# A change to a kernel

A Trainium2 kernel in Tile for eight cores. Each change is traced through the code before it is run; then its result is given, and at the end why.

## The inputs

From the reference program:

~~~python
D_MODEL = 1024
BATCH = 1
SEQ = 1024
DEPTH = 1
N_META = 16
ROPE_THETA = 10000.0
EPS = 1e-6
BLOCK_Q = 128
MLA_HEADS = 8
MLA_Q_RANK = 256
MLA_KV_RANK = 128
MLA_NOPE_DIM = 64
MLA_ROPE_DIM = 32
MLA_QK_DIM = MLA_NOPE_DIM + MLA_ROPE_DIM
MLA_V_DIM = 64
DSA_HEADS = 8
DSA_HEAD_DIM = 64
IDX_HEADS = 8
IDX_DIM = 64
TOPK_MAX = 256
MIX_WIDTH = MLA_HEADS * MLA_V_DIM + DSA_HEADS * DSA_HEAD_DIM
IN_SIZES = (MLA_Q_RANK, MLA_KV_RANK, MLA_ROPE_DIM,
            DSA_HEADS * DSA_HEAD_DIM, DSA_HEADS * DSA_HEAD_DIM, DSA_HEADS * DSA_HEAD_DIM,
            IDX_HEADS * IDX_DIM, IDX_DIM, IDX_HEADS)
C_IN = sum(IN_SIZES)
D_FF_RAW = -(-8 * D_MODEL // 3)
D_FF = -(-D_FF_RAW // 256) * 256
kernel_name = 'hybrid_mla_dsa_meta_layer'
_drawn_inputs = setup_float32
def setup_float32(seed: int = 0) -> dict:
    key = jax.random.key(0)
    ks = jax.random.split(key, 16)
    f32 = jnp.float32
    def w(k, shape, fan_in):
        return jax.random.normal(k, shape, f32) * (fan_in ** -0.5)
    def g(k, shape):
        return 1.0 + 0.02 * jax.random.normal(k, shape, f32)
    return {
        'x': jax.random.normal(ks[0], (BATCH, SEQ, D_MODEL), f32),
        'meta_tokens': jax.random.normal(ks[1], (N_META, D_MODEL), f32),
        'attn_norm_g': g(ks[2], (DEPTH, D_MODEL)),
        'w_in': w(ks[3], (DEPTH, D_MODEL, C_IN), D_MODEL),
        'mla_q_norm_g': g(ks[4], (DEPTH, MLA_Q_RANK)),
        'w_uq': w(ks[5], (DEPTH, MLA_Q_RANK, MLA_HEADS * MLA_QK_DIM), MLA_Q_RANK),
        'mla_kv_norm_g': g(ks[6], (DEPTH, MLA_KV_RANK)),
        'w_ukv': w(ks[7], (DEPTH, MLA_KV_RANK, MLA_HEADS * (MLA_NOPE_DIM + MLA_V_DIM)), MLA_KV_RANK),
        'w_o': w(ks[8], (DEPTH, MIX_WIDTH, D_MODEL), MIX_WIDTH),
        'ffn_norm_g': g(ks[9], (DEPTH, D_MODEL)),
        'w_gate': w(ks[10], (DEPTH, D_MODEL, D_FF), D_MODEL),
        'w_up': w(ks[11], (DEPTH, D_MODEL, D_FF), D_MODEL),
        'w_down': w(ks[12], (DEPTH, D_FF, D_MODEL), D_FF),
        'final_norm_g': g(ks[13], (D_MODEL,)),
    }
def setup_float32(seed=0):
    import zlib
    import numpy as np
    out = dict(_drawn_inputs(seed))
    spreads = {}
    factors = {'attn_norm_g': 5.028,
     'mla_q_norm_g': 8.0,
     'mla_kv_norm_g': 8.0,
     'ffn_norm_g': 3.887,
     'final_norm_g': 2.744}
    for name, (base, spread) in spreads.items():
        noise = np.random.default_rng([zlib.crc32(name.encode()), seed]).standard_normal(out[name].shape)
        drawn = base * np.exp(spread * noise) if base else spread * noise
        out[name] = __import__('jax').numpy.asarray(drawn.astype(out[name].dtype))
    for name, factor in factors.items():
        out[name] = (out[name] * factor).astype(out[name].dtype)
    return out
def setup_inputs():
    return {k: jnp.asarray(v).astype(jnp.bfloat16) for k, v in setup_float32(0).items()}
~~~

## The kernel

This version passes the check below.

~~~python
import ml_dtypes
import numpy as np
import concourse.bass as bass
from concourse import mybir
F32 = mybir.dt.float32
BF16 = mybir.dt.bfloat16
F16 = mybir.dt.float16
I32 = mybir.dt.int32
ALU = mybir.AluOpType
AF = mybir.ActivationFunctionType
AX = mybir.AxisListType
NEG = -1.0e30
EPS = 1e-6
NCORE = 8
NROUND = 7
def input_shard_spec():
    return {}
def _tables():
    def cs(pos, half):
        inv = np.power(np.float32(10000.0), -np.arange(half, dtype=np.float32) / np.float32(half)).astype(np.float32)
        ang = (pos.astype(np.float32)[:, None] * inv[None, :]).astype(np.float32).astype(np.float64)
        return np.cos(ang), np.sin(ang)
    def rows(pos):
        c, s = cs(pos, 32)
        c16, s16 = cs(pos, 16)
        return np.concatenate([c, c, -s, s, c16, c16, -s16, s16], axis=1)
    main = np.zeros((NCORE, 128, 320), np.float32)
    for c in range(NCORE):
        main[c, :, :192] = rows(16 + 8 * np.arange(128) + c)
        main[c, :, 192] = c
        main[c, :, 240:248] = np.arange(1, 9)
        sz = [2.0 / 3.0 ** (n + 1) for n in range(NROUND)]
        main[c, :, 256:258] = (1 + sz[0], -(1 + 2 * sz[0]))
        for n in range(NROUND):
            main[c, :, 258 + 2 * n:260 + 2 * n] = (sz[n], -sz[n])
            d = (0.0, sz[n]) if n == NROUND - 1 else (sz[n + 1] - sz[n], 2 * (sz[n] - sz[n + 1]))
            main[c, :, 288 + 2 * n:290 + 2 * n] = d
    meta = np.zeros((128, 256), np.float32)
    for q in range(4):
        meta[32 * q:32 * q + 16, :192] = rows(np.arange(16))
    return main, meta
def kernel(tc, ins, outs):
    nc = tc.nc
    V, S, G, T, SY = nc.vector, nc.scalar, nc.gpsimd, nc.tensor, nc.sync
    x = ins["x"]
    w_in = ins["w_in"][0].rearrange("(k p) c -> p k c", p=128)
    tabs = _tables()
    t_main = nc.inline_tensor(tabs[0], name="tmain")
    t_meta = nc.inline_tensor(tabs[1], name="tmeta")
    t_eyeb = nc.inline_tensor(np.eye(128).astype(ml_dtypes.bfloat16), name="teyeb")
    t_eyeh = nc.inline_tensor(np.eye(128).astype(np.float16), name="teyeh")
    pid = SY.partition_id()
    with (
        tc.sbuf_pool(name="cst", bufs=1) as cst,
        tc.sbuf_pool(name="wt", bufs=1) as wt,
        tc.sbuf_pool(name="wk", bufs=1) as wk,
        tc.sbuf_pool(name="wk2", bufs=2) as wk2,
        tc.sbuf_pool(name="pf4", bufs=3) as pf4,
        tc.sbuf_pool(name="pf2", bufs=6) as pf2,
        tc.sbuf_pool(name="pb2", bufs=4) as pb2,
        tc.sbuf_pool(name="pw", bufs=11) as pw,
        tc.psum_pool(name="psb", bufs=2) as psb,
        tc.psum_pool(name="pss", bufs=2) as pss,
    ):
        def f4(shape, dt=F32):
            return pf4.tile(shape, dt, name="f4", tag="f4")
        def f2(shape, dt=F32):
            return pf2.tile(shape, dt, name="f2", tag="f2")
        def b2(shape, dt=F16):
            return pb2.tile(shape, dt, name="b2", tag="b2")
        def W(shape):
            return pw.tile(shape, BF16, name="W", tag="W")
        def big(dt=F32, n=1024):
            return psb.tile([128, n], dt, name="big", tag="big")
        def sm(dt=F32, n=512):
            return pss.tile([128, n], dt, name="sm", tag="sm")
        def ac(dt=F32, n=512):
            return pss.tile([128, n], dt, name="ac", tag="ac")
        SYNC = mybir.DependencyInfo(mybir.DependencyClass.Sync, mybir.DependencyReason.DATA)
        def gate(dma, after):
            tc.add_manual_dep(dma.ins, after.ins.name, SYNC, reason="queue order")
        xb = cst.tile([128, 1024], BF16, name="xb")
        xmb = f2([16, 1024], BF16)
        tm = cst.tile([128, 320], F32, name="tm")
        tmm = cst.tile([128, 256], F32, name="tmm")
        eyeb = cst.tile([128, 128], BF16, name="eyeb")
        eyeh = cst.tile([128, 128], F16, name="eyeh")
        g8 = cst.tile([8, 128], BF16, name="g8")
        w_ki = wt.tile([128, 8, 72], BF16, name="w_ki")
        w_qi = W([128, 8, 512])
        gkv = cst.tile([128, 128], BF16, name="gkv")
        gq = cst.tile([128, 256], BF16, name="gq")
        w_kvr = wt.tile([128, 8, 160], BF16, name="w_kvr")
        w_cqq = W([128, 3584])
        w_cq = w_cqq[:, 0:2048].rearrange("p (k c) -> p k c", k=8)
        w_uq = w_cqq[:, 2048:3584].rearrange("p (k c) -> p k c", k=2)
        w_ukv = wt.tile([128, 1024], BF16, name="w_ukv")
        SY.dma_start(out=xb[:], in_=x.rearrange("o (i c) d -> (o c) i d", c=8)[bass.ds(pid, 1), :, :].rearrange("o i d -> (o i) d"))
        SY.dma_start(out=w_ki[:], in_=w_in[:, :, 2464:2536])
        S.dma_start(out=eyeb[:], in_=t_eyeb[:, :])
        S.dma_start(out=g8[:], in_=ins["attn_norm_g"][0].rearrange("(k p) -> k p", p=128))
        S.dma_start(out=xmb[:], in_=ins["meta_tokens"][:, :])
        warm = cst.tile([128, 1], F32, name="warm")
        mhalf = cst.tile([128, 1], F32, name="mhalf")
        V.memset(mhalf[:], -0.5)
        S.activation(out=warm[:], in_=mhalf[:], func=AF.Square)
        SY.dma_start(out=tm[:], in_=t_main[bass.ds(pid, 1), :, :].rearrange("o i d -> (o i) d"))
        S.dma_start(out=eyeh[:], in_=t_eyeh[:, :])
        S.dma_start(out=tmm[:], in_=t_meta[:, :])
        SY.dma_start(out=w_qi[:], in_=w_in[:, :, 1952:2464])
        SY.dma_start(out=w_kvr[:], in_=w_in[:, :, 256:416])
        S.dma_start(out=gkv[:], in_=ins["mla_kv_norm_g"][0:1, :].to_broadcast([128, 128]))
        S.dma_start(out=gq[:], in_=ins["mla_q_norm_g"][0:1, :].to_broadcast([128, 256]))
        SY.dma_start(out=w_cq, in_=w_in[:, :, 0:256])
        w_ks, w_vs, w_qs = W([128, 8, 512]), W([128, 8, 512]), W([128, 8, 512])
        gf = cst.tile([128, 1024], BF16, name="gf")
        gfin = cst.tile([128, 1024], BF16, name="gfin")
        junk = wk.tile([128, 1040], BF16, name="junk")
        junk2 = wk.tile([128, 1040], BF16, name="junk2")
        def rstd(dst, ss, n, np_=128):
            V.tensor_scalar(out=dst, in0=ss, scalar1=1.0 / n, scalar2=EPS, op0=ALU.mult, op1=ALU.add)
            G.tensor_tensor(out=dst, in0=dst, in1=mhalf[0:np_, :], op=ALU.pow)
        st = cst.tile([128, 64], F32, name="st")
        stm = cst.tile([16, 16], F32, name="stm")
        uh = wk.tile([128, 8, 144], BF16, name="uh")
        ul = wk.tile([128, 8, 144], BF16, name="ul")
        uf = wk.tile([128, 8, 160], F16, name="uf")
        onesf = cst.tile([128, 128], F32, name="onesf")
        diag = cst.tile([128, 128], F32, name="diag")
        gT = cst.tile([128, 8], F32, name="gT")
        KIV = pw.tile([128, 2, 8, 256], F16, name="KIV", tag="W")
        KI, KV = KIV[:, 0], KIV[:, 1]
        KR = cst.tile([128, 8, 128], F16, name="KR")
        KS = pw.tile([128, 8, 512], F16, name="KS", tag="W")
        VS = W([128, 8, 512])
        w_o = [W([128, 4, 1024]) for _ in range(2)]
        kiM = cst.tile([128, 2, 16], F16, name="kiM")
        kvM = cst.tile([128, 256], F16, name="kvM")
        krM = cst.tile([128, 128], F16, name="krM")
        ksM = cst.tile([128, 4, 16], F16, name="ksM")
        vsM = cst.tile([128, 512], BF16, name="vsM")
        kiL = wk.tile([128, 256], F16, name="kiL")
        kvL = wk.tile([128, 256], F16, name="kvL")
        krL = wk.tile([128, 128], F16, name="krL")
        ksL = wk.tile([128, 512], F16, name="ksL")
        vsL = wk.tile([128, 512], BF16, name="vsL")
        qiT = wk.tile([128, 8, 128], F16, name="qiT", tag="qi2")
        cqT = wk.tile([128, 2, 128], F16, name="cqT")
        qT = wk.tile([128, 4, 8, 32], F16, name="qT")
        qaT = wk.tile([128, 4, 8, 32], F16, name="qaT")
        qsT = wk.tile([128, 4, 4, 2, 32], F16, name="qsT")
        wukT = wk.tile([64, 8, 128], BF16, name="wukT", tag="wk2")
        score = wk.tile([128, 1040], F32, name="score")
        mask = cst.tile([128, 1024], BF16, name="mask")
        sel = cst.tile([128, 4, 4, 32], BF16, name="sel")
        groups = [list(range(8))]
        cc_cm = tc.collective(replica_groups=groups, shared_outs=[KIV[:], KR[:], KS[:], VS[:]], sems=5)
        cc = cc_cm.__enter__()
        ET = mybir.EngineType
        ms = tc.manual_schedule(engines={ET.PE})
        ms.__enter__()
        def send(slot, dst, src, pat="R p f -> S p R f", **kw):
            cc.remote_dma_broadcast_einops(dst, src, remote_sem=cc.sems[slot], repeat=pat, **kw)
            trig = cc.last_trigger
            cc.wait_inc(cc.sems[slot], 16, acquire=[dst])
            return trig
        SHUF = "R (b j) f -> S (R j) b f"
        G.memset(onesf[:], 1.0)
        dio = f4([128, 8, 8, 16], I32)
        G.iota(dio[:], pattern=[[128, 8], [1, 8], [8, 16]], base=0, channel_multiplier=-8)
        G.tensor_copy(sel[:], eyeb[:].rearrange("p (g q) -> p g q", g=4).unsqueeze(2).to_broadcast([128, 4, 4, 32]))
        pg = ac(BF16, 1024)
        T.transpose(pg[:, 0:8], g8[:], eyeb[0:8, 0:8])
        V.tensor_copy(gT[:], pg[:, 0:8])
        tt = f4([128, 8, 128])
        pt = sm(BF16, 1024)
        for k in range(8):
            T.transpose(pt[:, k * 128:(k + 1) * 128], xb[:, k * 128:(k + 1) * 128], eyeb[:])
        ptv = pt[:].rearrange("p (k c) -> p k c", k=8)
        S.activation(out=junk[:, 0:1024], in_=xb[:], func=AF.Square, accum_out=st[:, 0:1])
        for hf in range(2):
            c = slice(hf * 4, hf * 4 + 4)
            V.tensor_tensor(out=tt[:, c], in0=ptv[:, c], in1=gT[:, c].unsqueeze(2).to_broadcast([128, 4, 128]), op=ALU.mult)
            S.copy(out=uh[:, c, 0:128], in_=tt[:, c])
        rstd(st[:, 1:2], st[:, 0:1], 1024)
        for hf in range(2):
            c = slice(hf * 4, hf * 4 + 4)
            V.tensor_tensor(out=ul[:, c, 0:128], in0=tt[:, c], in1=uh[:, c, 0:128], op=ALU.subtract)
        def scaled(src, r, n, lo):
            V.tensor_scalar(out=diag[0:n, 0:n], in0=eyeh[0:n, 0:n], scalar1=r, scalar2=None, op0=ALU.mult)
            pr = ac()
            T.matmul(pr[:, 0:n], lhsT=onesf[0:n, :], rhs=diag[0:n, 0:n], start=True, stop=True)
            V.tensor_tensor(out=uf[:, :, lo:lo + n], in0=src, in1=pr[:, 0:n].unsqueeze(1).to_broadcast([128, 8, n]), op=ALU.mult)
        def proj(ps, w, lo, hi, both=False, meta=False, ks=range(8)):
            m = slice(128, 144) if meta else slice(0, 128)
            us = [uh, ul] if both else [uf]
            for k in ks:
                for j, u in enumerate(us):
                    T.matmul(ps, lhsT=u[:, k, m], rhs=w[:, k, lo:hi], start=(k == 0 and j == 0), stop=(k == 7 and j == len(us) - 1))
        def rope(out, src, nh, d, r, np_=128, tab=None, off=0, eng=None, add=None):
            tab = tm if tab is None else tab
            eng = eng or V
            h = d // 2
            o = off
            cos = tab[0:np_, o:o + d].unsqueeze(1).to_broadcast([np_, nh, d])
            ns = tab[0:np_, o + d:o + d + h].unsqueeze(1).to_broadcast([np_, nh, h])
            ps_ = tab[0:np_, o + d + h:o + 2 * d].unsqueeze(1).to_broadcast([np_, nh, h])
            A = f2([128, 512])
            B = f2([128, 512])
            Av = A[0:np_, 0:nh * d].rearrange("p (n d) -> p n d", n=nh)
            Bv = B[0:np_, 0:nh * d].rearrange("p (n d) -> p n d", n=nh)
            def mul(o_, i_, t_):
                if r is None:
                    eng.tensor_tensor(out=o_, in0=i_, in1=t_, op=ALU.mult)
                else:
                    eng.scalar_tensor_tensor(out=o_, in0=i_, scalar=r, in1=t_, op0=ALU.mult, op1=ALU.mult)
            mul(Av, src, cos)
            mul(Bv[:, :, 0:h], src[:, :, h:d], ns)
            mul(Bv[:, :, h:d], src[:, :, 0:h], ps_)
            (add or eng).tensor_tensor(out=out, in0=Av, in1=Bv, op=ALU.add)
        G.tensor_scalar(out=mask[:], in0=dio[:].rearrange("p a b c -> p (a b c)"), scalar1=tm[:, 192:193], scalar2=NEG, op0=ALU.is_gt, op1=ALU.mult)
        def split_hl(r, np_, eng):
            d = wk2.tile([128, 4, 64], F16, name="kid")
            rb = r[0:np_, :].unsqueeze(1).to_broadcast([np_, 2, 64])
            eng.tensor_copy(d[0:np_, 0:2, :], rb)
            eng.tensor_tensor(out=d[0:np_, 2:4, :], in0=rb, in1=d[0:np_, 0:2, :], op=ALU.subtract)
            return d
        def ki_T(d, np_, dst):
            p2 = sm(F16, 1024)
            dv = d[0:np_].rearrange("p a b -> p (a b)")
            for j in range(2):
                T.transpose(p2[:, j * np_:(j + 1) * np_], dv[:, j * 128:(j + 1) * 128], eyeh[0:np_, 0:np_])
            S.copy(out=dst, in_=p2[:, 0:2 * np_])
        def kv_a(ps, np_, meta, tab, so=2):
            ss = (stm if meta else st)
            S.activation(out=junk[0:np_, 0:128], in_=ps[0:np_, 0:128], func=AF.Square, accum_out=ss[0:np_, so:so + 1])
            kr = wk2.tile([128, 32], F32, name="krs")
            S.copy(out=kr[0:np_, :], in_=ps[0:np_, 128:160])
            r = wk2.tile([128, 32], F16, name="krr")
            rstd(ss[0:np_, so + 1:so + 2], ss[0:np_, so:so + 1], 128, np_)
            rope(r[0:np_, :].unsqueeze(1), kr[0:np_, :].unsqueeze(1), 1, 32, None, np_, tab, 128, eng=G)
            return r
        def kv_b(ps, np_, meta, dr, so=2):
            ss = (stm if meta else st)
            V.scalar_tensor_tensor(out=dr[0:np_, :], in0=ps[0:np_, 0:128], scalar=ss[0:np_, so + 1:so + 2], in1=gkv[0:np_, :], op0=ALU.mult, op1=ALU.mult)
        def kv_T(r, np_, dt, dr):
            p2 = sm(F16, 1024)
            T.transpose(p2[:, 0:np_], dr[0:np_, :], eyeh[0:np_, 0:np_])
            T.transpose(p2[64:96, 128:128 + np_], r[0:np_, :], eyeh[0:np_, 0:np_])
            S.copy(out=dt[:, 0:np_], in_=p2[:, 0:np_])
            S.copy(out=dt[64:96, 128:128 + np_], in_=p2[64:96, 128:128 + np_])
        def qi_rows(pq):
            qr = f2([128, 4, 64])
            rope(qr[:], pq[:, 0:256].rearrange("p (n d) -> p n d", n=4), 4, 64, st[:, 1:2])
            qd = b2([128, 4, 128])
            S.copy(out=qd[:, :, 0:64], in_=qr[:])
            return qr, qd
        def qi_lo(qr, qd):
            V.tensor_tensor(out=qd[:, :, 64:128], in0=qr[:], in1=qd[:, :, 0:64], op=ALU.subtract)
        def qi_T(qd, hf):
            p2 = ac(F16, 1024)
            for h in range(4):
                T.transpose(p2[:, h * 128:(h + 1) * 128], qd[:, h, :], eyeh[:])
            S.copy(out=qiT[:, hf * 4:hf * 4 + 4, :].rearrange("p a b -> p (a b)"), in_=p2[:, 0:512])
        pmt = ac(BF16, 1024)
        for k in range(8):
            T.transpose(pmt[:, k * 16:(k + 1) * 16], xmb[:, k * 128:(k + 1) * 128], eyeb[0:16, 0:16])
        pki = sm()
        proj(pki[:, 0:72], w_ki, 0, 72, both=True)
        kir = wk2.tile([128, 64], F32, name="kir")
        rope(kir[:].unsqueeze(1), pki[:, 0:64].unsqueeze(1), 1, 64, st[:, 1:2])
        kd = split_hl(kir, 128, V)
        V.tensor_scalar(out=st[:, 8:16], in0=pki[:, 64:72], scalar1=(8 ** -0.5) * 0.125, scalar2=st[:, 1:2], op0=ALU.mult, op1=ALU.mult)
        junkm = f2([16, 1024], BF16)
        S.activation(out=junkm[:], in_=xmb[:], func=AF.Square, accum_out=stm[:, 0:1])
        rstd(stm[:, 1:2], stm[:, 0:1], 1024, 16)
        tmt = f2([128, 8, 16])
        V.tensor_tensor(out=tmt[:], in0=pmt[:, 0:128].rearrange("p (k c) -> p k c", k=8), in1=gT[:].unsqueeze(2).to_broadcast([128, 8, 16]), op=ALU.mult)
        V.tensor_copy(uh[:, :, 128:144], tmt[:])
        V.tensor_tensor(out=ul[:, :, 128:144], in0=tmt[:], in1=uh[:, :, 128:144], op=ALU.subtract)
        pq0 = ac()
        proj(pq0[:, 0:256], w_qi, 0, 256, both=True, ks=range(4))
        ki_T(kd, 128, kiL[:])
        s_ki = send(0, KI, kiL[:])
        gate(SY.dma_start(out=w_ukv[:], in_=ins["w_ukv"][0]), s_ki)
        gate(SY.dma_start(out=w_uq, in_=ins["w_uq"][0].rearrange("(k p) c -> p k c", p=128)), s_ki)
        gate(SY.dma_start(out=w_ks[:], in_=w_in[:, :, 928:1440]), s_ki)
        gate(SY.dma_start(out=w_vs[:], in_=w_in[:, :, 1440:1952]), s_ki)
        G.memset(kvL[:], 0.0)
        G.memset(uf[:, :, 144:160], 0.0)
        G.memset(kvM[:], 0.0)
        G.memset(krM[:], 0.0)
        proj(pq0[:, 0:256], w_qi, 0, 256, both=True, ks=range(4, 8))
        qr0, qd0 = qi_rows(pq0)
        qi_lo(qr0, qd0)
        pq1 = sm()
        proj(pq1[:, 0:256], w_qi, 256, 512, both=True, ks=range(4))
        scaled(tt[:], st[:, 1:2], 128, 0)
        proj(pq1[:, 0:256], w_qi, 256, 512, both=True, ks=range(4, 8))
        qi_T(qd0, 0)
        scaled(tmt[:], stm[:, 1:2], 16, 128)
        qr1, qd1 = qi_rows(pq1)
        qi_lo(qr1, qd1)
        G.memset(qT[96:128], 0.0)
        def KB(t, c0):
            return t[:, :, c0:c0 + 128].rearrange("p r (b j) -> p b r j", j=16)
        KIv = [KB(KI, 0), KB(KI, 128)]
        def idx_mm(h):
            pb = big()
            for half in range(2):
                for t in range(2):
                    T.matmul(pb[:, half * 512:(half + 1) * 512], lhsT=qiT[:, h, :], rhs=KIv[t][:, half * 4:half * 4 + 4], start=(t == 0), stop=(t == 1))
            return pb
        def idx_acc(h, pb):
            rl = f4([128, 1024])
            S.activation(out=rl[:], in_=pb[:], func=AF.Relu)
            if h == 0:
                V.tensor_scalar(out=score[:, 0:1024], in0=rl[:], scalar1=st[:, 8:9], scalar2=None, op0=ALU.mult)
            else:
                V.scalar_tensor_tensor(out=score[:, 0:1024], in0=rl[:], scalar=st[:, 8 + h:9 + h], in1=score[:, 0:1024], op0=ALU.mult, op1=ALU.add)
        X = {}
        groups_ff = [(0, 4), (4, 4), (8, 4), (12, 4), (16, 4), (20, 2)]
        wg_d = ins["w_gate"][0].rearrange("(k p) c -> p k c", p=128)
        wu_d = ins["w_up"][0].rearrange("(k p) c -> p k c", p=128)
        wd_d = ins["w_down"][0].rearrange("(k p) c -> p k c", p=128)
        ffw = []
        def ff_load(n, after=None):
            for _ in range(n):
                b0, nb = groups_ff[len(ffw) // 3]
                which = len(ffw) % 3
                if which < 2:
                    t = W([128, 8, 512])
                    d = SY.dma_start(out=t[:, :, 0:nb * 128], in_=(wg_d, wu_d)[which][:, :, b0 * 128:(b0 + nb) * 128])
                else:
                    t = W([128, 4, 1024])
                    d = SY.dma_start(out=t[:, 0:nb, :], in_=wd_d[:, b0:b0 + nb, :])
                if after is not None:
                    gate(d, after)
                ffw.append(t)
        def c0():
            X["pc"] = ac()
            proj(X["pc"][:, 0:256], w_cq, 0, 256)
        def p0():
            S.activation(out=junk[:, 0:256], in_=X["pc"][:, 0:256], func=AF.Square, accum_out=st[:, 4:5])
            rstd(st[:, 5:6], st[:, 4:5], 256)
        def c1():
            X["pkv"] = sm()
            proj(X["pkv"][:, 0:160], w_kvr, 0, 160)
        def p1():
            X["krr"] = kv_a(X["pkv"], 128, False, tm)
            X["cqn"] = wk.tile([128, 256], F16, name="cqn")
            V.scalar_tensor_tensor(out=X["cqn"][:], in0=X["pc"][:, 0:256], scalar=st[:, 5:6], in1=gq[:], op0=ALU.mult, op1=ALU.mult)
        def c2():
            qi_T(qd1, 1)
            X["pki"] = ac()
            proj(X["pki"][0:16, 0:72], w_ki, 0, 72, both=True, meta=True)
        def p2():
            kb(X["pkv"], 128, False, krL)
            X["kis"] = wk2.tile([128, 64], F32, name="kir")
            S.mul(out=X["kis"][0:16, :], in_=X["pki"][0:16, 0:64], mul=stm[:, 1:2])
            kr = wk2.tile([128, 64], F32, name="kirr")
            rope(kr[0:16, :].unsqueeze(1), X["kis"][0:16, :].unsqueeze(1), 1, 64, None, 16, tmm, eng=G)
            X["kdm"] = split_hl(kr, 16, G)
        kb = kv_b
        def c3():
            X["pcq"] = sm(F16, 1024)
            for k in range(2):
                T.transpose(X["pcq"][:, k * 128:(k + 1) * 128], X["cqn"][:, k * 128:(k + 1) * 128], eyeh[:])
        def p3():
            S.copy(out=cqT[:].rearrange("p a b -> p (a b)"), in_=X["pcq"][:, 0:256])
        def c4():
            kv_T(X["krr"], 128, kvL, krL)
            send(1, KV, kvL[:])
            s_kr = send(2, KR[:], krL[:], SHUF, sizes={"b": 8})
            gate(SY.dma_start(out=w_qs[:], in_=w_in[:, :, 416:928]), s_kr)
            for i in range(2):
                gate(SY.dma_start(out=w_o[i][:], in_=ins["w_o"][0].rearrange("(k p) c -> p k c", p=128)[:, 4 * i:4 * i + 4, :]), s_kr)
            gate(SY.dma_start(out=gf[:], in_=ins["ffn_norm_g"][0:1, :].to_broadcast([128, 1024])), s_kr)
            gate(SY.dma_start(out=gfin[:], in_=ins["final_norm_g"].rearrange("(o d) -> o d", o=1).to_broadcast([128, 1024])), s_kr)
            ff_load(2, s_kr)
            X["puk"] = ac(BF16, 1024)
            for h in range(8):
                T.transpose(X["puk"][:, h * 128:(h + 1) * 128], w_ukv[:, h * 128:(h + 1) * 128], eyeb[:])
        def p4():
            S.copy(out=wukT[:].rearrange("p a b -> p (a b)"), in_=X["puk"][0:64, :])
        def c5():
            X["pu"] = []
            for mk, h0, h1 in ((sm, 0, 5), (ac, 5, 8)):
                ps = mk()
                X["pu"].append(ps)
                for k in range(2):
                    T.matmul(ps[:, 0:96 * (h1 - h0)], lhsT=cqT[:, k, :], rhs=w_uq[:, k, 96 * h0:96 * h1], start=(k == 0), stop=(k == 1))
        def p5():
            X["qm"] = wk.tile([128, 8, 96], F16, name="qm")
            for ps, h0, h1 in ((X["pu"][0], 0, 5), (X["pu"][1], 5, 8)):
                v = ps[:, 0:96 * (h1 - h0)].rearrange("p (n d) -> p n d", n=h1 - h0)
                rope(X["qm"][:, h0:h1, 64:96], v[:, :, 64:96], h1 - h0, 32, None, 128, tm, 128)
                S.copy(out=X["qm"][:, h0:h1, 0:64], in_=v[:, :, 0:64])
            ff_load(1)
        def c6():
            ki_T(X["kdm"], 16, kiM[:].rearrange("p a b -> p (a b)"))
            X["pkm"] = sm()
            proj(X["pkm"][0:16, 0:160], w_kvr, 0, 160, meta=True)
        def p6():
            X["krm"] = kv_a(X["pkm"], 16, True, tmm)
        def c7():
            pm = ac()
            for h in range(8):
                for t in range(2):
                    T.matmul(pm[:, h * 16:(h + 1) * 16], lhsT=qiT[:, h, :], rhs=kiM[:, t, :], start=(t == 0), stop=(t == 1))
            rm = wk.tile([128, 8, 16], F32, name="rm")
            S.activation(out=rm[:].rearrange("p a b -> p (a b)"), in_=pm[:, 0:128], func=AF.Relu)
            V.tensor_tensor(out=rm[:], in0=rm[:], in1=st[:, 8:16].unsqueeze(2).to_broadcast([128, 8, 16]), op=ALU.mult)
            V.tensor_reduce(out=score[:, 1024:1040], in_=rm[:].rearrange("p a b -> p b a"), axis=AX.X, op=ALU.add)
            pq = ac(F16, 1024)
            for h in range(8):
                T.transpose(pq[0:96, h * 128:(h + 1) * 128], X["qm"][:, h, :], eyeh[:])
            S.mul(out=qT[0:96], in_=pq[0:96, :].rearrange("p (h g q) -> p g h q", h=8, g=4), mul=96 ** -0.5)
        cpe = [c0, c1, c2, c3, c4, c5, c6, c7]
        cpo = [p0, p1, p2, p3, p4, p5, p6]
        for h in range(8):
            pb = idx_mm(h)
            if h:
                cpo[h - 1]()
            idx_acc(h, pb)
            cpe[h]()
        Pb = []
        for par in range(2):
            row = []
            for g in range(4):
                n = 256 * (g + 1)
                t = wk.tile([128, n + 128], BF16, name=f"P{par}{g}")
                G.memset(t[:, n + 16:n + 128], 0.0)
                row.append(t)
            Pb.append(row)
        G.memset(qsT[:], 0.0)
        G.memset(vsM[:], 0.0)
        sm_t = cst.tile([128, 128], F32, name="smt")
        oT = wk.tile([128, 8, 128], BF16, name="oT", tag="qi2")
        oc = wk.tile([128, 8, 128], BF16, name="oc", tag="wk2")
        dmask = cst.tile([128, 1040], BF16, name="dmask")
        KVa, KVr = KB(KV, 0), KB(KV, 128)
        KSv = [KB(KS, 128 * a) for a in range(4)]
        def chunks(g):
            return [(0, 2 * g + 2)] if g < 2 else [(0, 4), (4, 2 * g + 2)]
        def mla_q(hg, g):
            return (t[:, g, 4 * hg:4 * hg + 4, :].rearrange("p h q -> p (h q)") for t in (qaT, qT))
        def mla_s(ps, hg, g):
            qa, qr_ = mla_q(hg, g)
            for b0, b1 in chunks(g):
                o = ps[:, 128 * b0:128 * b1]
                T.matmul(o, lhsT=qa, rhs=KVa[:, b0:b1], start=True, stop=False)
                T.matmul(o, lhsT=qr_, rhs=KVr[:, b0:b1], start=False, stop=True)
            c = slice(256 * g, 256 * g + 256)
            T.matmul(ps[:, c], lhsT=sel[:, g].rearrange("p h q -> p (h q)"), rhs=mask[:, c], start=False, stop=True, skip_group_check=True)
        def mla_m(o, hg, g):
            qa, qr_ = mla_q(hg, g)
            T.matmul(o, lhsT=qa, rhs=kvM[:, 0:16], start=True, stop=False)
            T.matmul(o, lhsT=qr_, rhs=kvM[:, 128:144], start=False, stop=True)
        def mla_pv(t):
            p, pT, nb = ac(), t["pT"], t["nb"]
            for i in range(nb):
                T.matmul(p[:, 0:128], lhsT=pT[:, i, :], rhs=KR[:, i, :] if i < nb - 1 else krM[:], start=(i == 0), stop=(i == nb - 1))
            t["od"] = wk2.tile([128, 128], BF16, name="od")
            S.mul(out=t["od"][:], in_=p[:, 0:128], mul=t["su"])
        def mla_o(t):
            hg, g = t["hg"], t["g"]
            p2 = sm(BF16, 1024)
            T.transpose(p2[:, 0:128], t["od"][:], eyeb[:])
            S.copy(out=oc[:, 4 * hg:4 * hg + 4, 32 * g:32 * g + 32], in_=p2[:, 0:128].rearrange("p (h q) -> p h q", h=4))
        def dsa_s(ps, hg, g):
            for b0, b1 in chunks(g):
                for a in range(2):
                    o = ps[64 * a:64 * a + 64, 128 * b0:128 * b1]
                    T.matmul(o, lhsT=qsT[:, g, 2 * hg + a].rearrange("p b q -> p (b q)"), rhs=KSv[2 * hg + a][:, b0:b1], start=True, stop=False)
                    T.matmul(o, lhsT=sel[:, g, 0:2].rearrange("p h q -> p (h q)"), rhs=dmask[:, 128 * b0:128 * b1], start=False, stop=True)
        def dsa_m(o, hg, g):
            for a in range(2):
                T.matmul(o[64 * a:64 * a + 64], lhsT=qsT[:, g, 2 * hg + a].rearrange("p b q -> p (b q)"), rhs=ksM[:, 2 * hg + a, :], start=True, stop=False)
                T.matmul(o[64 * a:64 * a + 64], lhsT=sel[:, g, 0:2].rearrange("p h q -> p (h q)"), rhs=dmask[:, 1024:1040], start=False, stop=True)
        def dsa_pv(t):
            p, pT, nb, hg = ac(), t["pT"], t["nb"], t["hg"]
            for i in range(nb):
                for h in range(4):
                    hh = 4 * hg + h
                    rhs = VS[:, i, hh * 64:hh * 64 + 64] if i < nb - 1 else vsM[:, hh * 64:hh * 64 + 64]
                    T.matmul(p[32 * h:32 * h + 32, 0:64], lhsT=pT[:, i, 32 * h:32 * h + 32], rhs=rhs, start=(i == 0), stop=(i == nb - 1), tile_position=(0, 32 * h))
            t["od"] = wk2.tile([128, 128], BF16, name="od")
            S.mul(out=t["od"][:].rearrange("p (a b) -> p a b", a=2), in_=p[:, 0:64].unsqueeze(1).to_broadcast([128, 2, 64]), mul=t["su"])
        def dsa_o(t):
            hg, g = t["hg"], t["g"]
            p2 = sm(BF16, 1024)
            T.transpose(p2[:, 0:128], t["od"][:], eyeb[:])
            for b in range(2):
                iv = p2[64 * b:64 * b + 64, 0:128].rearrange("p (a b q) -> p a b q", a=2, b=2)[:, :, b, :]
                S.copy(out=oT[64 * b:64 * b + 64, 4 + 2 * hg:6 + 2 * hg, 32 * g:32 * g + 32], in_=iv)
        tiles = []
        for kind in range(2):
            for g in (3, 2, 1, 0):
                for hg in range(2):
                    n_ = len(tiles)
                    tiles.append(dict(kind=kind, hg=hg, g=g, n=256 * (g + 1), nb=2 * g + 3, P=Pb[hg][g],
                                      nm=sm_t[:, 4 * n_:4 * n_ + 1], nm2=sm_t[:, 4 * n_ + 1:4 * n_ + 2],
                                      su=sm_t[:, 4 * n_ + 2:4 * n_ + 3], su2=sm_t[:, 4 * n_ + 3:4 * n_ + 4]))
        def meta3(kind):
            p9 = ac()
            m9 = wk2.tile([128, 2, 16], F32, name="m9")
            for hg in range(2):
                (dsa_m if kind else mla_m)(p9[:, 16 * hg:16 * hg + 16], hg, 3)
            S.copy(out=m9[:].rearrange("p a b -> p (a b)"), in_=p9[:, 0:32])
            n2 = wk2.tile([128, 2], F32, name="n9")
            V.tensor_reduce(out=n2[:], in_=m9[:], axis=AX.X, op=ALU.max, negate=True)
            for hg in range(2):
                tiles[8 * kind + hg]["m9"] = m9[:, hg, :]
                tiles[8 * kind + hg]["n9"] = n2[:, hg:hg + 1]
        def s_S(t):
            t["ps"] = big()
            (dsa_s if t["kind"] else mla_s)(t["ps"], t["hg"], t["g"])
            if t["g"] < 3:
                (dsa_m if t["kind"] else mla_m)(t["ps"][:, t["n"]:t["n"] + 16], t["hg"], t["g"])
        def s_max(t):
            n = t["n"]
            if t["g"] < 3:
                V.tensor_reduce(out=t["nm"], in_=t["ps"][:, 0:n + 16], axis=AX.X, op=ALU.max, negate=True)
            else:
                V.tensor_reduce(out=t["nm"], in_=t["ps"][:], axis=AX.X, op=ALU.max, negate=True)
                V.tensor_tensor(out=t["nm"], in0=t["nm"], in1=t["n9"], op=ALU.min)
        def s_exp(t):
            n, P = t["n"], t["P"]
            if t["g"] < 3:
                S.activation(out=P[:, 0:n + 16], in_=t["ps"][:, 0:n + 16], func=AF.Exp, bias=t["nm"], accum_out=t["su"])
            else:
                S.activation(out=P[:, 0:n], in_=t["ps"][:], func=AF.Exp, bias=t["nm"], accum_out=t["su"])
                S.activation(out=P[:, n:n + 16], in_=t["m9"], func=AF.Exp, bias=t["nm"], accum_out=t["su2"])
        def s_sum(t):
            if t["g"] == 3:
                V.tensor_tensor(out=t["su"], in0=t["su"], in1=t["su2"], op=ALU.add)
            V.reciprocal(t["su"], t["su"])
        def s_T(t):
            nb = t["nb"]
            split = [nb] if nb <= 5 else [(nb + 1) // 2, nb // 2]
            t["pT"] = wk2.tile([128, 9, 128], BF16, name="pT")
            i0 = 0
            for k, ns in enumerate(split):
                pp = sm(BF16, 1024)
                for i in range(ns):
                    b = i0 + i
                    T.transpose(pp[:, i * 128:(i + 1) * 128], t["P"][:, b * 128:b * 128 + 128], eyeb[:])
                (S.copy if k == len(split) - 1 and nb != 5 else V.tensor_copy)(out=t["pT"][:, i0:i0 + ns, :].rearrange("p a b -> p (a b)"), in_=pp[:, 0:ns * 128])
                i0 += ns
        def s_PV(t):
            (dsa_pv if t["kind"] else mla_pv)(t)
        def s_O(t):
            (dsa_o if t["kind"] else mla_o)(t)
        A = st[:, 16:17]
        stp = cst.tile([128, 64], F32, name="stp")
        cur = cst.tile([128, 2 * NROUND + 2], F32, name="cur")
        nxt = cst.tile([128, 2 * NROUND], F32, name="nxt")
        tv = cst.tile([128, 8], F32, name="tv")
        cn = cst.tile([128, 2 * NROUND], F32, name="cn")
        def topk_begin():
            V.tensor_reduce(out=A, in_=score[:], axis=AX.X, op=ALU.max, apply_absolute_value=True)
            V.tensor_scalar(out=A, in0=A, scalar1=1.0001, scalar2=1e-20, op0=ALU.mult, op1=ALU.add)
            V.tensor_scalar(out=st[:, 17:18], in0=A, scalar1=2.0, scalar2=None, op0=ALU.mult)
            V.tensor_scalar(out=score[:, 1024:1040], in0=score[:, 1024:1040], scalar1=st[:, 17:18], scalar2=None, op0=ALU.add)
            V.tensor_scalar(out=cur[:, 0:2], in0=tm[:, 256:258], scalar1=A, scalar2=None, op0=ALU.mult)
            V.scalar_tensor_tensor(out=score[:, 0:1024], in0=score[:, 0:1024], scalar=st[:, 17:18], in1=mask[:], op0=ALU.add, op1=ALU.add)
        def topk_count(n):
            V.tensor_scalar(out=junk[:], in0=score[:], scalar1=cur[:, 2 * n:2 * n + 1], scalar2=None, op0=ALU.is_ge, op1=ALU.add, accum_out=cn[:, 2 * n:2 * n + 1])
            S.activation(out=junk2[:], in_=score[:], func=AF.Sign, bias=cur[:, 2 * n + 1:2 * n + 2], accum_out=cn[:, 2 * n + 1:2 * n + 2])
            if n == 0:
                V.tensor_scalar(out=stp[:], in0=tm[:, 256:320], scalar1=A, scalar2=None, op0=ALU.mult)
            V.tensor_tensor(out=nxt[:, 2 * n:2 * n + 2], in0=cur[:, 2 * n:2 * n + 2], in1=stp[:, 32 + 2 * n:34 + 2 * n], op=ALU.add)
        def topk_step(n):
            c1, c2 = cn[:, 2 * n:2 * n + 1], cn[:, 2 * n + 1:2 * n + 2]
            V.tensor_scalar(out=c1, in0=c1, scalar1=255.5, scalar2=None, op0=ALU.is_ge)
            V.tensor_scalar(out=c2, in0=c2, scalar1=511.0 - 1040.0, scalar2=c1, op0=ALU.is_ge, op1=ALU.add)
            V.scalar_tensor_tensor(out=cur[:, 2 * n + 2:2 * n + 4], in0=stp[:, 2 + 2 * n:4 + 2 * n], scalar=c2, in1=nxt[:, 2 * n:2 * n + 2], op0=ALU.mult, op1=ALU.add)
        top, ntop = cur[:, 2 * NROUND:2 * NROUND + 1], cur[:, 2 * NROUND + 1:2 * NROUND + 2]
        def topk_finish():
            S.activation(out=junk2[:], in_=score[:], func=AF.Sign, bias=ntop, accum_out=tv[:, 4:5])
            cand = pf4.tile([128, 1040], F32, name="f4", tag="f4")
            V.scalar_tensor_tensor(out=cand[:], in0=score[:], scalar=top, in1=score[:], op0=ALU.is_lt, op1=ALU.mult)
            v8 = cst.tile([128, 8], F32, name="v8")
            V.max(out=v8[:], in_=cand[:])
            V.tensor_scalar(out=tv[:, 5:6], in0=tv[:, 4:5], scalar1=-0.5, scalar2=256.0 - 520.0, op0=ALU.mult, op1=ALU.add)
            V.tensor_scalar(out=tv[:, 5:6], in0=tv[:, 5:6], scalar1=8.0, scalar2=0.5, op0=ALU.min, op1=ALU.add)
            o8 = cst.tile([128, 8], F32, name="o8")
            V.tensor_scalar(out=o8[:], in0=tm[:, 240:248], scalar1=tv[:, 5:6], scalar2=None, op0=ALU.is_le)
            V.scalar_tensor_tensor(out=o8[:, 0:7], in0=o8[:, 1:8], scalar=-1.0, in1=o8[:, 0:7], op0=ALU.mult, op1=ALU.add)
            V.scalar_tensor_tensor(out=o8[:], in0=o8[:], scalar=1.0, in1=v8[:], op0=ALU.mult, op1=ALU.mult, accum_out=tv[:, 6:7])
            V.tensor_scalar(out=tv[:, 6:7], in0=tv[:, 6:7], scalar1=-1.0e29, scalar2=None, op0=ALU.max)
            V.tensor_scalar(out=dmask[:], in0=score[:], scalar1=tv[:, 6:7], scalar2=NEG, op0=ALU.is_lt, op1=ALU.mult)
        def meta_cols(w):
            ps = sm()
            for k in range(8):
                for q in range(4):
                    T.matmul(ps[32 * q:32 * q + 32, 0:128], lhsT=uf[:, k, 128:160], rhs=w[:, k, 128 * q:128 * q + 128], start=(k == 0), stop=(k == 7), tile_position=(0, 32 * q))
            return ps
        def e0():
            X["pks"] = ac()
            proj(X["pks"][:], w_ks, 0, 512)
        def q0():
            X["ksr"] = f2([128, 512])
            S.copy(out=X["ksr"][:], in_=X["pks"][:])
            X["ksq"] = b2([128, 8, 64])
            rope(X["ksq"][:], X["ksr"][:].rearrange("p (n d) -> p n d", n=8), 8, 64, None, eng=G)
        def e1():
            X["pvs"] = ac()
            proj(X["pvs"][:], w_vs, 0, 512)
        def q1():
            S.copy(out=vsL[:], in_=X["pvs"][:])
        def e2():
            X["pqs"] = ac()
            proj(X["pqs"][:], w_qs, 0, 512)
        def q2():
            X["qsr"] = f2([128, 512])
            S.copy(out=X["qsr"][:], in_=X["pqs"][:])
        def e3():
            X["pk2"] = ac(F16, 1024)
            rv = X["ksq"][:].rearrange("p (a b) d -> p a (b d)", a=4)
            for a in range(4):
                T.transpose(X["pk2"][:, a * 128:(a + 1) * 128], rv[:, a, :], eyeh[:])
            X["pmk"] = meta_cols(w_ks)
        def q3():
            S.copy(out=ksL[:], in_=X["pk2"][:, 0:512])
            send(3, KS[:], ksL[:])
            s_vs = send(4, VS[:], vsL[:], SHUF, sizes={"b": 8})
            X["qsq"] = b2([128, 8, 64])
            rope(X["qsq"][:], X["qsr"][:].rearrange("p (n d) -> p n d", n=8), 8, 64, None, eng=G)
            X["ksmr"] = f2([128, 128])
            X["ksmq"] = wk2.tile([128, 2, 64], F16, name="ksmq")
            S.copy(out=X["ksmr"][:], in_=X["pmk"][:, 0:128])
            rope(X["ksmq"][:], X["ksmr"][:].rearrange("p (n d) -> p n d", n=2), 2, 64, None, 128, tmm, eng=G)
        def e4():
            X["pmv"] = meta_cols(w_vs)
        def q4():
            for q in range(4):
                S.copy(out=vsM[0:16, 128 * q:128 * q + 128], in_=X["pmv"][32 * q:32 * q + 16, 0:128])
        def e6():
            X["pqT"] = ac(F16, 1024)
            qv = X["qsq"][:].rearrange("p (a b) d -> p a (b d)", a=4)
            for a in range(4):
                T.transpose(X["pqT"][:, a * 128:(a + 1) * 128], qv[:, a, :], eyeh[:])
            X["pkT"] = sm(F16, 1024)
            T.transpose(X["pkT"][:, 0:128], X["ksmq"][:].rearrange("p a b -> p (a b)"), eyeh[:])
        def q6():
            pv = X["pqT"][:, 0:512].rearrange("p (a g q) -> p g a q", a=4, g=4)
            S.mul(out=qsT[0:64, :, :, 0, :], in_=pv[0:64], mul=0.125)
            S.mul(out=qsT[64:128, :, :, 1, :], in_=pv[64:128], mul=0.125)
            S.copy(out=ksM[:], in_=X["pkT"][:, 0:128].rearrange("p (a x) -> p a x", x=32)[:, :, 0:16])
        none = lambda: None
        epe = [e0, e1, e2, e3, e4, none, e6, none]
        epo = [q0, q1, q2, q3, q4, none, q6, none]
        kv_b(X["pkm"], 16, True, krM)
        topk_begin()
        pa = big()
        for h in range(8):
            T.matmul(pa[:, h * 128:(h + 1) * 128], lhsT=wukT[:, h, :], rhs=qT[0:64, :, h, :], start=True, stop=True)
        S.copy(out=qaT[:], in_=pa[:].rearrange("p (h g q) -> p g h q", h=8, g=4))
        kv_T(X["krm"], 16, kvM, krM)
        s_S(tiles[0])
        meta3(0)
        topk_count(0)
        s_S(tiles[1])
        s_max(tiles[0])
        s_exp(tiles[0])
        topk_step(0)
        s_max(tiles[1])
        for i in range(8):
            t = tiles[i]
            if i < 6:
                topk_count(i + 1)
            elif i == 6:
                topk_finish()
            if i == 0:
                s_exp(tiles[1])
            s_T(t)
            s_sum(t)
            if i + 2 < 8:
                s_S(tiles[i + 2])
            if i < 6:
                topk_step(i + 1)
            if i:
                s_O(tiles[i - 1])
            s_PV(t)
            if i + 2 < 8:
                s_max(tiles[i + 2])
                s_exp(tiles[i + 2])
            if i:
                epo[i - 1]()
            epe[i]()
        s_O(tiles[7])
        po = ac()
        for a in range(4):
            for b in range(2):
                h = 2 * a + b
                T.matmul(po[64 * b:64 * b + 64, a * 128:(a + 1) * 128], lhsT=w_ukv[:, h * 128 + 64:h * 128 + 128], rhs=oc[:, h, :], start=True, stop=True)
        S.copy(out=oT[:, 0:4, :].rearrange("p a b -> p (a b)"), in_=po[:])
        h1 = f4([128, 1024])
        hg = b2([128, 1024], BF16)
        hgT = b2([128, 8, 128], BF16)
        def out_proj(k0):
            ph = big()
            for half in range(2):
                c = slice(half * 512, half * 512 + 512)
                for k in range(k0, k0 + 4):
                    T.matmul(ph[:, c], lhsT=oT[:, k, :], rhs=w_o[k // 4][:, k % 4, c], start=(k == k0), stop=(k == k0 + 3))
                V.tensor_tensor(out=h1[:, c], in0=ph[:, c], in1=(xb if k0 == 0 else h1)[:, c], op=ALU.add)
                if k0:
                    V.tensor_tensor(out=hg[:, c], in0=h1[:, c], in1=gf[:, c], op=ALU.mult)
                    S.activation(out=junk[:, c], in_=h1[:, c], func=AF.Square, accum_out=st[:, 20 + half:21 + half])
        meta3(1)
        for t in tiles[8:10]:
            s_S(t)
            s_max(t)
            s_exp(t)
        for i in range(8, 16):
            t = tiles[i]
            s_T(t)
            s_sum(t)
            if i > 8:
                s_O(tiles[i - 1])
            if i + 2 < 16:
                s_S(tiles[i + 2])
            s_PV(t)
            if i + 2 < 16:
                s_max(tiles[i + 2])
                s_exp(tiles[i + 2])
            if i == 13:
                out_proj(0)
        s_O(tiles[15])
        cc_cm.__exit__(None, None, None)
        def rows_T(half):
            p2 = sm(BF16, 1024)
            for k in range(4):
                T.transpose(p2[:, k * 128:(k + 1) * 128], hg[:, half * 512 + k * 128:half * 512 + (k + 1) * 128], eyeb[:])
            S.copy(out=hgT[:, 4 * half:4 * half + 4, :].rearrange("p a b -> p (a b)"), in_=p2[:, 0:512])
        def rms(dst, s0):
            V.tensor_tensor(out=st[:, s0:s0 + 1], in0=st[:, s0:s0 + 1], in1=st[:, s0 + 1:s0 + 2], op=ALU.add)
            rstd(dst, st[:, s0:s0 + 1], 1024)
        S.activation(out=warm[:], in_=tiles[15]["su"], func=AF.Silu)
        out_proj(4)
        rows_T(0)
        rows_T(1)
        rms(st[:, 22:23], 20)
        V.tensor_scalar(out=diag[:], in0=eyeh[:], scalar1=st[:, 22:23], scalar2=None, op0=ALU.mult)
        Rb = f2([128, 128])
        mT = cst.tile([128, 22, 128], BF16, name="mT")
        ph2 = big()
        pgu = {}
        def ff_gu(i):
            b0, nb = groups_ff[i]
            if len(ffw) < 3 * i + 3:
                ff_load(3 * i + 3 - len(ffw))
            pgu[i] = (sm(), ac())
            for b in range(nb):
                for ps_, w in zip(pgu[i], ffw[3 * i:3 * i + 2]):
                    for k in range(8):
                        T.matmul(ps_[:, b * 128:(b + 1) * 128], lhsT=w[:, k, b * 128:(b + 1) * 128], rhs=hgT[:, k, :], start=(k == 0), stop=(k == 7))
        def ff_act(i):
            b0, nb = groups_ff[i]
            pg, pu = pgu.pop(i)
            n = nb * 128
            v = lambda t: t[:, 0:n].rearrange("p (b q) -> p b q", b=nb)
            rb = Rb[:].unsqueeze(1).to_broadcast([128, nb, 128])
            sg = f2([128, 512])
            su = f2([128, 512])
            V.tensor_tensor(out=v(sg), in0=v(pg), in1=rb, op=ALU.mult)
            V.tensor_tensor(out=v(su), in0=v(pu), in1=rb, op=ALU.mult)
            S.activation(out=sg[:, 0:n], in_=sg[:, 0:n], func=AF.Silu)
            V.tensor_tensor(out=mT[:, b0:b0 + nb, :].rearrange("p a b -> p (a b)"), in0=su[:, 0:n], in1=sg[:, 0:n], op=ALU.mult)
        def ff_down(i, halves=range(2)):
            b0, nb = groups_ff[i]
            for half in halves:
                c = slice(half * 512, half * 512 + 512)
                for b in range(nb):
                    T.matmul(ph2[:, c], lhsT=mT[:, b0 + b, :], rhs=ffw[3 * i + 2][:, b, c], start=(b0 + b == 0), stop=(b0 + b == 21))
        ff_gu(0)
        pr = ac()
        T.matmul(pr[:, 0:128], lhsT=onesf[:], rhs=diag[:], start=True, stop=True)
        S.copy(out=Rb[:], in_=pr[:, 0:128])
        ff_act(0)
        for i in range(1, 6):
            ff_gu(i)
            ff_act(i)
            if i < 5:
                ff_down(i - 1)
        yo = b2([128, 1024], BF16)
        y = f4([128, 1024])
        for half in range(2):
            c = slice(half * 512, half * 512 + 512)
            ff_down(4, [half])
            ff_down(5, [half])
            V.tensor_tensor(out=h1[:, c], in0=ph2[:, c], in1=h1[:, c], op=ALU.add)
            S.activation(out=junk[:, c], in_=h1[:, c], func=AF.Square, accum_out=st[:, 24 + half:25 + half])
            V.tensor_tensor(out=y[:, c], in0=h1[:, c], in1=gfin[:, c], op=ALU.mult)
        rms(st[:, 26:27], 24)
        S.mul(out=yo[:, 0:512], in_=y[:, 0:512], mul=st[:, 26:27])
        V.tensor_scalar(out=yo[:, 512:1024], in0=y[:, 512:1024], scalar1=st[:, 26:27], scalar2=None, op0=ALU.mult)
        every = [W([128, 8, 512]) for _ in range(2)]
        ms.__exit__(None, None, None)
        with tc.collective(replica_groups=groups, shared_outs=[e[:] for e in every], sems=2) as c2:
            for i, e in enumerate(every):
                c2.remote_dma_broadcast_einops(e[:], yo[:, i * 512:i * 512 + 512], remote_sem=c2.sems[i], repeat="R p f -> S p R f")
            for i, e in enumerate(every):
                c2.wait_inc(c2.sems[i], 16, acquire=[e[:]])
                SY.dma_start(out=outs[0][0].rearrange("(i r) d -> i r d", r=8)[:, :, i * 512:i * 512 + 512], in_=e[:])
~~~

## The check

Each version is built for the chip and then run in the instruction-level simulator with its race detector on. The run must end, and the outputs must be finite and agree with the reference within bounds. A version can fail by a data race, a semaphore race, a deadlock, NaN or inf, wrong values, a read of memory that it has not written, or a refusal by the build. The simulator fills memory that was never written with NaN and refuses most reads of bytes that still belong to an earlier tile. Tile gives a tile its slot at its first write; tiles of one tag take their slots in the order in which the code first writes them, while other ready work may be reordered; a deadlock over slots is found when the kernel is built.

## Change 1, to the kernel above

~~~diff
--- before.py
+++ after.py
@@ -2,6 +2,7 @@
 import numpy as np
 import concourse.bass as bass
 from concourse import mybir
+from concourse.libnrt import PhysicalAddress, get_dma_mask_from_physical, logical_to_physical_core_id
 F32 = mybir.dt.float32
 BF16 = mybir.dt.bfloat16
 F16 = mybir.dt.float16
@@ -700,16 +701,16 @@
         h1 = f4([128, 1024])
         hg = b2([128, 1024], BF16)
         hgT = b2([128, 8, 128], BF16)
-        def out_proj(k0):
-            ph = big()
-            for half in range(2):
+        def out_proj(halves, ks):
+            for half, ph in halves:
                 c = slice(half * 512, half * 512 + 512)
-                for k in range(k0, k0 + 4):
-                    T.matmul(ph[:, c], lhsT=oT[:, k, :], rhs=w_o[k // 4][:, k % 4, c], start=(k == k0), stop=(k == k0 + 3))
-                V.tensor_tensor(out=h1[:, c], in0=ph[:, c], in1=(xb if k0 == 0 else h1)[:, c], op=ALU.add)
-                if k0:
-                    V.tensor_tensor(out=hg[:, c], in0=h1[:, c], in1=gf[:, c], op=ALU.mult)
-                    S.activation(out=junk[:, c], in_=h1[:, c], func=AF.Square, accum_out=st[:, 20 + half:21 + half])
+                for k in ks:
+                    T.matmul(ph[:, 0:512], lhsT=oT[:, k, :], rhs=w_o[k // 4][:, k % 4, c], start=(k == 0), stop=(k == 7))
+        def out_add(half, ph):
+            c = slice(half * 512, half * 512 + 512)
+            V.tensor_tensor(out=h1[:, c], in0=ph[:, 0:512], in1=xb[:, c], op=ALU.add)
+            V.tensor_tensor(out=hg[:, c], in0=h1[:, c], in1=gf[:, c], op=ALU.mult)
+            S.activation(out=junk[:, c], in_=h1[:, c], func=AF.Square, accum_out=st[:, 20 + half:21 + half])
         meta3(1)
         for t in tiles[8:10]:
             s_S(t)
@@ -727,8 +728,12 @@
             if i + 2 < 16:
                 s_max(tiles[i + 2])
                 s_exp(tiles[i + 2])
-            if i == 13:
-                out_proj(0)
+            if i == 14:
+                po_h = [(0, big())]
+                out_proj(po_h, range(4))
+        po_h.append((1, big()))
+        out_proj(po_h[1:], range(4))
+        out_proj(po_h, [4, 5])
         s_O(tiles[15])
         cc_cm.__exit__(None, None, None)
         def rows_T(half):
@@ -739,15 +744,17 @@
         def rms(dst, s0):
             V.tensor_tensor(out=st[:, s0:s0 + 1], in0=st[:, s0:s0 + 1], in1=st[:, s0 + 1:s0 + 2], op=ALU.add)
             rstd(dst, st[:, s0:s0 + 1], 1024)
-        S.activation(out=warm[:], in_=tiles[15]["su"], func=AF.Silu)
-        out_proj(4)
+        for hh in po_h:
+            out_proj([hh], [6, 7])
+            out_add(*hh)
+        S.activation(out=warm[:], in_=oT[:, 7, 0:1], func=AF.Silu)
         rows_T(0)
         rows_T(1)
         rms(st[:, 22:23], 20)
         V.tensor_scalar(out=diag[:], in0=eyeh[:], scalar1=st[:, 22:23], scalar2=None, op0=ALU.mult)
         Rb = f2([128, 128])
         mT = cst.tile([128, 22, 128], BF16, name="mT")
-        ph2 = big()
+        ph2 = [big(), big()]
         pgu = {}
         def ff_gu(i):
             b0, nb = groups_ff[i]
@@ -775,7 +782,7 @@
             for half in halves:
                 c = slice(half * 512, half * 512 + 512)
                 for b in range(nb):
-                    T.matmul(ph2[:, c], lhsT=mT[:, b0 + b, :], rhs=ffw[3 * i + 2][:, b, c], start=(b0 + b == 0), stop=(b0 + b == 21))
+                    T.matmul(ph2[half][:, 0:512], lhsT=mT[:, b0 + b, :], rhs=ffw[3 * i + 2][:, b, c], start=(b0 + b == 0), stop=(b0 + b == 21))
         ff_gu(0)
         pr = ac()
         T.matmul(pr[:, 0:128], lhsT=onesf[:], rhs=diag[:], start=True, stop=True)
@@ -786,23 +793,33 @@
             ff_act(i)
             if i < 5:
                 ff_down(i - 1)
+        every = [W([128, 8, 512]) for _ in range(2)]
+        for e in every:
+            G.memset(e[:], 0.0)
         yo = b2([128, 1024], BF16)
         y = f4([128, 1024])
         for half in range(2):
             c = slice(half * 512, half * 512 + 512)
             ff_down(4, [half])
             ff_down(5, [half])
-            V.tensor_tensor(out=h1[:, c], in0=ph2[:, c], in1=h1[:, c], op=ALU.add)
+            V.tensor_tensor(out=h1[:, c], in0=ph2[half][:, 0:512], in1=h1[:, c], op=ALU.add)
             S.activation(out=junk[:, c], in_=h1[:, c], func=AF.Square, accum_out=st[:, 24 + half:25 + half])
             V.tensor_tensor(out=y[:, c], in0=h1[:, c], in1=gfin[:, c], op=ALU.mult)
         rms(st[:, 26:27], 24)
         S.mul(out=yo[:, 0:512], in_=y[:, 0:512], mul=st[:, 26:27])
         V.tensor_scalar(out=yo[:, 512:1024], in0=y[:, 512:1024], scalar1=st[:, 26:27], scalar2=None, op0=ALU.mult)
-        every = [W([128, 8, 512]) for _ in range(2)]
         ms.__exit__(None, None, None)
         with tc.collective(replica_groups=groups, shared_outs=[e[:] for e in every], sems=2) as c2:
+            for arm in tc.SwitchCoreId([ET.Pool], n=128):
+                rank = arm.logical % NCORE
+                chip = [logical_to_physical_core_id(arm.logical - rank + r) for r in range(NCORE)]
+                to = PhysicalAddress.from_phys(chip[0], node_id=0)
+                for i, e in enumerate(every):
+                    c2.remote_dma(e[:, rank, :], yo[:, i * 512:i * 512 + 512], remote_sem=c2.sems[i], pid=to.pnc, routing_id=to.rid,
+                                  dma_engine_mask=get_dma_mask_from_physical(chip[rank], chip[0]))
+                if rank == 0:
+                    total = sum(get_dma_mask_from_physical(c, chip[0]).bit_count() for c in chip)
+                    for i, e in enumerate(every):
+                        c2.wait_inc(c2.sems[i], total, acquire=[e[:]])
             for i, e in enumerate(every):
-                c2.remote_dma_broadcast_einops(e[:], yo[:, i * 512:i * 512 + 512], remote_sem=c2.sems[i], repeat="R p f -> S p R f")
-            for i, e in enumerate(every):
-                c2.wait_inc(c2.sems[i], 16, acquire=[e[:]])
                 SY.dma_start(out=outs[0][0].rearrange("(i r) d -> i r d", r=8)[:, :, i * 512:i * 512 + 512], in_=e[:])
~~~

### Trace

1. Hunks in order.
 - Import of `PhysicalAddress`, `get_dma_mask_from_physical`, `logical_to_physical_core_id`.
 - `out_proj` now takes (half, ph) pairs and a list of k. `out_add` is new. It touches tag `big`, `xb`, `gf`, `h1`, `hg`, `junk` and `st[:,20:22]`.
 - At `i == 14` the first `big()` is taken. After the loop come the second `big()`, k 0..3 for half 1, and k 4, 5 for both halves.
 - After `s_O(tiles[15])`, k 6, 7 and `out_add` run per half, and the `Silu` warm-up moves behind them.
 - `ph2` becomes two `big` tiles of which columns 0:512 are used.
 - `every` is allocated earlier and zeroed by `G.memset` (tag `W`).
 - The last exchange becomes `remote_dma` to rank 0 in `SwitchCoreId` arms, with the waits on rank 0 only.

2. PSUM slots of `big`. A tile is [128,1024] fp32 = 4 KiB, two banks; two slots take 4 banks, and `sm` and `ac` with two slots each take the other 4. Does the PE order still permit every tile? `tiles[14]["ps"]` is written and read by `s_exp` in trip i=12, and `tiles[15]["ps"]` in trip i=13. In trip 14, `i + 2 < 16` is false, so no new score tile is taken. `po_h[0]` takes the slot of tile 14 and `po_h[1]` that of tile 15, both after readers that precede them. `ph2 = [big(), big()]` needs both `po_h` tiles to be released. Their last readers are the first lines of the two `out_add` calls, which depend on nothing in the feed-forward part. No cycle over slots arises here.

3. Accumulation groups. Half 0 opens with `start=(k == 0)` at i=14, stays open over trip 15, and closes at k=7. Each half lies in the first bank of its own `big` tile. Could another group's start clear its bits? The Trainium skill's PSUM page says that a starting matmul clears the whole 2 KiB bank over the quadrants written. The matmuls between go to `sm` and `ac` banks, or to the other `big` slot, so neither partial sum is cleared. For `ph2[0]` and `ph2[1]`, start is at block 0 and stop at block 21: `ff_down(0)` starts each half, and `ff_down(5,[half])` with b0=20, nb=2 ends it.

4. Is `oT` complete before each k? k 0..3 is written by `S.copy(out=oT[:, 0:4, :]...` before the second attention. `dsa_o` writes `4 + 2 * hg:6 + 2 * hg`: k 4, 5 from hg=0, k 6, 7 from hg=1. The hg=0 tiles are 8, 10, 12, 14; `s_O(tiles[14])` runs in trip 15, and `out_proj(po_h, [4, 5])` follows the loop. Tile 15 is hg=1, and its `s_O` precedes `[6, 7]`. All 8 blocks are produced before they are read, and each half sums k=0..7 once.

5. Arithmetic of the residual. Formerly h1 = first half-sum + xb, then + second half-sum. Now h1 = full sum + xb, the same quantity up to fp32 rounding. `hg` and the Square come from the finished `h1`. `hg` inside `out_add` is the b2 tile: the loops that use that name are inside functions or ran before the assignment. `warm` reads `oT[:, 7, 0:1]`, 128 partitions of written bf16.

6. Read of `ph2` at the end: `ph2[half][:, 0:512]` matches what `ff_down` writes. `h1[:, c]` still has its own columns. One PSUM input and one SBUF input are legal on VectorE.

7. Tag `W`, 11 slots. Tiles in the order in which the code allocates them: `w_qi`, `w_cqq`, three DSA weights, `KIV`, `KS`, `VS`, two `w_o`, 18 FF tiles, then two `every`: 30. Does an early memset starve an FF load? `ff_gu(5)` loads tiles 16 to 18 of the FF set before `every` is written in code order, so `every` comes last in the tag. Down-projections 4 and 5 still need 2 of the FF tiles; nothing they wait for waits for the memset. Each tile is 8 KiB per partition, and the slot count is unchanged.

8. Is the memset legal and ordered? GpSimd writes SBUF, which is allowed. On core 0 the peers write `e` remotely. Could a peer's data land before the zero? `e` is in `shared_outs` of the collective, so the local memset is an earlier write to a tile the collective hands out. The collective's own ready lines are not printed; the dependence on a written tile is the kind Tile tracks. The old version likewise relied on the entry of the collective to protect reused `W` slots.

9. The sends. Each rank writes `e[:, rank, :]`, [128,512] bf16, from `yo[:, i*512:i*512+512]`, the same shape. On rank 0 the eight writes cover all of `e[:, 0..7, :]` without overlap. The target address is chip[0], the rank-0 core of the group, for every arm: for logical 0..7, `arm.logical - rank` = 0. Row r of the group goes to slot r, and the output rearrange `(i r) d` with r=8 agrees with x's `(i c)`.

10. The semaphores. Each i has its own `c2.sems[i]`, so no wait can be met by the other transfer. The wait total is the sum over sources of the bits in the very mask each source gives as `dma_engine_mask`. The old 16 was for a broadcast; the new total is formed from the masks, with one increment per participating engine, which agrees with the DMA page's account of each engine posting +1. Whether `remote_dma` counts exactly so is decided in lines not printed. Ranks 1..7 receive nothing and do not wait, so none hangs.

11. Output read. On rank 0, `SY.dma_start(... in_=e[:])` comes after the switch with `wait_inc(..., acquire=[e[:]])`. On ranks 1..7 it reads the zeros of the memset; without it those bytes would be unwritten or belong to older `W` tiles. No peer writes there, so no race on those cores.

12. Do zeros on ranks 1..7 violate the check? Inputs are replicated (`input_shard_spec` is empty), and the old code delivered the full result everywhere. Whether outputs of all cores are compared, or only the first core's, is not in the printed lines. If all are, cores 1..7 give finite wrong values. The memset exists only to keep those stores defined, which fits a layout in which core 0 carries the result; this stays open.

13. Weighing. The compute restructuring closes fully: slots, banks, k order, residual. The riskiest new access is the remote write into core 0's `e`, closed by `c2.wait_inc(c2.sems[i], total, acquire=[e[:]])` and by the collective's hold on `shared_outs`. The remaining risks are the zero outputs of seven cores and the unprinted rules of the switch arms. No printed line establishes a failure, so a pass is the likelier forecast, with wrong values next.

Verdict before the run: it passes the check (chance of passing: 66 in 100).

### Result

The version passed the check.

## Why change 1 passed

A near version read memory that it had not written, or went out of bounds:

~~~text
concourse.bass_interp.WorkerFailure: Worker process crashed during simulation: 3 (exit code 1), 4 (exit code 1), 5 (exit code 1), 6 (exit code 1), 7 (exit code 1), 8 (exit code 1)
Worker 3 raised RuntimeError: Attempt to read data for sbuf tensor W_2119 (id: 211) accessed memory that's potentially conflicting with
- W_1708 (line 73, id: 186)
(The other workers' errors are in this exception's `raised`, and on stderr.)
~~~

From that version to this one:

~~~diff
--- before.py
+++ after.py
@@ -794,4 +794,7 @@
             if i < 5:
                 ff_down(i - 1)
+        every = [W([128, 8, 512]) for _ in range(2)]
+        for e in every:
+            G.memset(e[:], 0.0)
         yo = b2([128, 1024], BF16)
         y = f4([128, 1024])
@@ -806,5 +809,4 @@
         S.mul(out=yo[:, 0:512], in_=y[:, 0:512], mul=st[:, 26:27])
         V.tensor_scalar(out=yo[:, 512:1024], in0=y[:, 512:1024], scalar1=st[:, 26:27], scalar2=None, op0=ALU.mult)
-        every = [W([128, 8, 512]) for _ in range(2)]
         ms.__exit__(None, None, None)
         with tc.collective(replica_groups=groups, shared_outs=[e[:] for e in every], sems=2) as c2:
~~~

The riskiest spot is `every` on the seven cores that receive nothing. Under the new sends only rank 0's `e[:, rank, :]` is filled, yet every core still runs `SY.dma_start(out=outs[0][0]...` with `in_=e[:]`. Without a local write `every` on the other ranks holds bytes of an older `W` tile.

The near version differs only there: `every = [W([128, 8, 512]) for _ in range(2)]` stood after the scaling of `yo`, with no memset. Its message names a read of `W_2119` that conflicts with `W_1708`; the lines that differ touch no tile but `every` and remove the fault, so `W_2119` is an `every` tile; `W_1708` was made by `W` at line 73 too, and is an earlier tile of the tag. The listed crashes are of workers 3 to 8, six of them.

`G.memset(e[:], 0.0)` writes all 8 x 512 columns of both tiles on every core, so the store reads defined bytes.

On rank 0 the eight sources fill rows 0 to 7. `c2.wait_inc(c2.sems[i], total, acquire=[e[:]])` only declares the count, but the store reads `e[:]`, so it waits: after the join, for the largest total over the arms. That the store on a core that receives nothing may not read an `every` that was never written locally comes from the message and from the check's stated refusal of bytes that still belong to an earlier tile.

On a chip. No chip run of this version is shown, and a pass in the simulator leaves that open.

The trace in hindsight. The forecast was right. Step 11 decided it: without the memset, the bytes on ranks 1 to 7 "would be unwritten or belong to older `W` tiles", which is the near version's message.

Step 10's "Ranks 1..7 receive nothing and do not wait" is false of the final store: it follows the join, where the other arms are padded up to the largest total, so it waits on those ranks too; none hangs. Step 7's "Each tile is 8 KiB per partition" is false of `w_cqq`, whose 3584 bf16 columns are 7 KiB; a slot is sized to the largest tile of its tag, so nothing turns on it.

Steps 8 and 10 rested on left-out lines, the collective's ready signals and how `remote_dma` counts. The pass settles both for the simulator. Step 12's doubt also closes: zeros on seven cores did not fail this check, though how outputs are compared is not printed.

To carry over. When an all-core broadcast becomes a send to one core while every core still stores the receive buffer, check that each core that receives nothing writes that whole buffer locally before its store reads it.
